# A change to a kernel

A Trainium2 kernel in raw Bass. Each change is traced through the code before it is run; then its result is given, and at the end why.

## The inputs

From the reference program:

~~~python
D_MODEL = 1024
BATCH = 1
SEQ = 256
DEPTH = 2
GRID_W = 64
CTX_LEN = 256
HEAD_DIM = 64
ATT_WIDTH = D_MODEL // 2
ML_WIDTH = D_MODEL // 4
POOL_WIDTH = D_MODEL - ATT_WIDTH - ML_WIDTH
MIX_WIDTH = ATT_WIDTH + ML_WIDTH + POOL_WIDTH
ATT_HEADS = ATT_WIDTH // HEAD_DIM
ATT_KV_HEADS = ATT_HEADS // 4
KV_WIDTH = ATT_KV_HEADS * HEAD_DIM
ML_HEADS = ML_WIDTH // HEAD_DIM
POOL_WINDOWS = (2, 4, 8, 16)
POOL_GROUPS = len(POOL_WINDOWS)
POOL_GROUP_DIM = POOL_WIDTH // POOL_GROUPS
N_GATES = 4 * ML_HEADS
IN_SPLITS = (ATT_WIDTH, KV_WIDTH, KV_WIDTH, ML_WIDTH, ML_WIDTH, ML_WIDTH, ML_WIDTH, N_GATES, POOL_WIDTH)
IN_WIDTH = sum(IN_SPLITS)
IN_OFFSETS = tuple(int(o) for o in np.cumsum(IN_SPLITS)[:-1])
D_FF = -(-8 * D_MODEL // (3 * 256)) * 256
Q_BLOCK = 128
CHUNK = 128
ROPE_THETA = 10000.0
EPS = 1e-6
F32 = jnp.float32
DEPTH_2 = 1
NORM_EPS = 1e-6
D_FF_2 = 2816
ATTN_HEAD_DIM = 64
ATTN_HEADS_PER_GROUP = 4
ATTN_GROUPS = ((128, 1), (512, 4), (2048, 16))
def setup_inputs(seed=0):
    out = dict(first_inputs(seed))
    for name, value in second_inputs(seed + 1).items():
        if name != "x":
            out[name + "_2"] = value
    return out
def setup_inputs(seed=0):
    import zlib
    import numpy as np
    out = dict(_drawn_inputs(seed))
    spreads = {}
    factors = {'q_norm': 8.0,
     'k_norm': 8.0,
     'ml_norm': 7.679,
     'gate_bias_2': 4.885,
     'rwkv_w2_2': 8.0,
     'rwkv_a0_2': 4.299,
     'rwkv_a2_2': 4.651,
     'rwkv_k_k_2': 5.367,
     'rwkv_k_a_2': 3.812,
     'rwkv_ln_w_2': 4.188,
     'rwkv_ln_b_2': 8.0,
     'ffn2_norm_2': 3.095}
    for name, (base, spread) in spreads.items():
        noise = np.random.default_rng([zlib.crc32(name.encode()), seed]).standard_normal(out[name].shape)
        drawn = base * np.exp(spread * noise) if base else spread * noise
        out[name] = jnp.asarray(drawn.astype(out[name].dtype))
    for name, factor in factors.items():
        out[name] = (out[name] * factor).astype(out[name].dtype)
    return out
~~~

## The kernel

This version passes the check below. Parts that the changes do not touch are left out, as marked.

~~~python
from contextlib import ExitStack
import numpy as np
import concourse.bass as bass
from concourse import mybir
F32 = mybir.dt.float32
F32R = mybir.dt.float32r
ALU = mybir.AluOpType
ACT = mybir.ActivationFunctionType
AX = mybir.AxisListType.X
P = 128
D = 1024
KT = D // P
T = 256
TA = 2 * T
HD = 64
DEPTH = 2
FF = 2816
FT = FF // P
ADA_UNITS, ADA_COLS = 24, 256
ADA_FIRST = 2 * D // ADA_COLS
# ... lines 21 to 30 left out
RING = 3
W_SLOTS = 3
AQ, MQ, MO, MK, AK, FM_TILES = 0, 4, 6, 8, 10, 11
MV, MG, AV, PP, TM = 0, 260, 276, 404, 660
TMA, TMB = 272, TM - AV
# ... lines 36 to 83 left out
        lo, hi = np.maximum(t - w // 2, 0), np.minimum(t + w // 2, T)
# ... lines 85 to 116 left out
CONSTS = constant_table()
COMMON = ("ident", "ones", "blockones", "fold")
# ... lines 119 to 125 left out
CONST_N = COMMON_N + max(ONE_N + COND_N, TWO_N)
# ... lines 127 to 131 left out
PAR_AT, PAR_N = column_map([(f"{n}{l}", k) for l in range(DEPTH) for n, k in PAR1] + PAR2)
# ... lines 133 to 141 left out
for _l in range(DEPTH):
# ... lines 143 to 164 left out
    for tt, (lo, hi) in ((0, a), (1, a), (0, b), (1, b), (2, a), (3, a), (2, b), (3, b)):
# ... lines 166 to 179 left out
UNITS, FIRST_OF_KIND = [], {}
# ... lines 181 to 184 left out
        FIRST_OF_KIND[name] = _count[kind]
    UNITS.append((name, i, COLUMNS[name][i], kind, _count[kind]))
    _count[kind] += 1
def load_all(name):
    for i in range(len(COLUMNS[name])):
        load_next(name, i)
ADA_STEPS = 13
# ... lines 192 to 201 stand in the diff
        for _x, (_p, _i) in enumerate(FILL_UNITS):
            if fill_split_step(_l, _x) == _n:
                load_next(f"{_p}{_l}", _i)
        if _l == 0 and 0 <= _n < ADA_STEPS:
            load_next("ada0", ADA_FIRST + _n)
# ... lines 207 to 209 left out
        for _i in range(_f):
# ... lines 211 to 217 left out
        for _i in range(len(COLUMNS[f"down{_l}_{_x}"])):
# ... lines 219 to 223 left out
for _n, _, _ in PHASES[[n for n, _, _ in PHASES].index("up2_0"):]:
    load_all(_n)
SPLIT_UNITS = [u for u, x in enumerate(UNITS) if x[3] == "split"]
RAW_UNITS = [u for u, x in enumerate(UNITS) if x[3] == "raw"]
GROUPS, FIRST_GROUP = [], {}
def groups(name, n, banks, act, dve, at=None):
    FIRST_GROUP[name] = len(GROUPS)
    for x in range(n):
        bank = (GROUPS[-1][0] + GROUPS[-1][1]) % 4 if GROUPS else 0
# ... lines 233 to 240 left out
for _l in range(DEPTH):
    groups(f"tma{_l}", 1, 4, 1, 1)
    for _i, (_tile, _full) in enumerate(FM_ORDER[:FILL_FROM]):
# ... lines 244 to 249 left out
for _i in range(6):
# ... lines 251 to 268 left out
for _u in SPLIT_UNITS:
    _n, _i = UNITS[_u][:2]
# ... lines 271 to 282 left out
    elif _n[:2] == "fm":
        _l = int(_n[2])
        _end = max(fill_group(_l, x) for x, p in enumerate(FILL[_l]) if p[:2] == ("fm", _i))
    elif _n[:3] == "tmb":
        _l = int(_n[3])
# ... lines 288 to 297 left out
for _s, _u in enumerate(SPLIT_UNITS):
    _n, _i = UNITS[_u][:2]
# ... lines 300 to 308 left out
NORMS = [(0, TA), (0, TA), (0, TA), (T, T)] + [(T, T)] * 5
LATE = {4: 5, 7: 7}
# ... lines 311 to 317 stand in the diff
    def __init__(self, eng, sem):
        self.eng, self.sem, self.n = eng, sem, 0
# ... lines 320 to 323 left out
def build(nc, dram, out):
    ctx = ExitStack()
    with ctx:
        def sb(name, *shape):
            return ctx.enter_context(nc.sbuf_tensor(name, [P, *shape], F32))
        def sem(name):
            return ctx.enter_context(nc.semaphore(name))
        xT = sb("xT", KT, TA)
# ... lines 332 to 337 left out
        const = sb("const", CONST_N)
        par = sb("par", PAR_N)
        mod = [sb(f"mod{x}", 48, 2) for x in range(DEPTH)]
        scl = [sb(f"scl{x}", 2, KT, 2) for x in range(DEPTH)]
        eps_col = sb("eps_col", 8)
        late_gain, late_root = sb("late_gain", KT), sb("late_root", KT)
        root_col = sb("root_col", 8)
# ... lines 345 to 348 left out
        H_IN = TM_AT + 4 * TM
# ... lines 350 to 365 left out
        h_in = over("h_in", H_IN, [KT, 2, TA])
# ... lines 367 to 380 left out
        ps = ctx.enter_context(nc.psum_tensor("ps", [P, 8, 512], F32))
        def K(name):
            at, n = CONST_AT[name]
            return const[:, at:at + n]
        def C(name, j=0, n=1, rows=slice(0, P)):
            at, _ = PAR_AT[name]
            return par[rows, at + j:at + j + n]
# ... lines 388 to 395 left out
        square = a(3 * TA).rearrange("p (b t) -> p b t", b=3)
        rstd = a(TA)
        stage_buf = a(2 * TA).rearrange("p (b n) -> p b n", b=2)
        proj = work[:, PROJ:TM_AT].rearrange("p (m t) -> p m t", t=TA)
        tm = work[:, TM_AT:H_IN].rearrange("p (k c) -> p k c", c=TM)
        par_in, const_in, first_in, x_in, second_in, lora2_in = (sem(f"{x}_in") for x in ("par", "const", "first", "x", "second", "lora2"))
        loaded = [sem(f"loaded{j}") for j in range(RING)]
        raw_done, unit_done = sem("raw_done"), sem("unit_done")
        w_high, w_low = sem("w_high"), sem("w_low")
        group_done, act_emptied, dve_emptied = sem("group_done"), sem("act_emptied"), sem("dve_emptied")
        chains = {e: sem(f"{e}_chain") for e in ("act", "dve", "pool")}
        stored = sem("stored")
        links = {}
        def link(ins):
            links["dve"](ins)
        def alink(ins):
            links["act"](ins)
        def load_unit(sp, u):
            name, i, cols, _, _ = UNITS[u]
            if GATES_AT <= u < GATES_AT + RING:
                sp.wait_ge(gates_done, (2 * KT - 2, 2 * KT - 2, 2 * KT)[u - GATES_AT])
            elif u >= RING:
                _, _, _, kind, x = UNITS[u - RING]
                if kind == "raw":
                    sp.wait_ge(raw_done, x + 1)
                else:
                    sp.wait_ge(w_low, x + 1)
            sp.dma_start(ring[:, u % RING, 0:cols], dram[f"w_{name}"][i, :, 0:cols]).then_inc(loaded[u % RING], 16)
# ... lines 424 to 428 left out
        def load_gate(sp, j):
            if j < 4:
                sp.wait_ge(w_low, UNITS[GATES_AT - (3, 3, 1, 1)[j]][4] + 1)
            else:
                sp.wait_ge(gates_done, j - 3)
            sp.dma_start(gate_raw[j % 4], dram["w_gates"][j]).then_inc(gate_in[j % 4], 16)
# ... lines 435 to 457 left out
        def act_split(act, upto):
            while split_upto["act"] < min(upto, len(SPLIT_UNITS)):
                s = split_upto["act"]
                u = SPLIT_UNITS[s]
                cols = UNITS[u][2]
                act.wait_ge(loaded[u % RING], 16 * (u // RING + 1))
                if HAD[s] is not None:
                    kind, count = RELEASE[HAD[s]]
                    act.wait_ge(group_done if kind == "group" else unit_done, count)
                act.activation(slots[SLOT[s]][:, 0, 0:cols], ring[:, u % RING, 0:cols], ACT.Copy).then_inc(w_high, 1)
                split_upto["act"] += 1
        def dve_split(dve, upto):
            while split_upto["dve"] < min(upto, len(SPLIT_UNITS)):
                s = split_upto["dve"]
                u = SPLIT_UNITS[s]
                cols = UNITS[u][2]
                dve.wait_ge(w_high, s + 1)
                dve.tensor_tensor(slots[SLOT[s]][:, 1, 0:cols], ring[:, u % RING, 0:cols], slots[SLOT[s]][:, 0, 0:cols],
                                  ALU.subtract).then_inc(w_low, 1)
                split_upto["dve"] += 1
        def pe_weights(pe, s):
            pe.wait_ge(w_low, s + 1)
        def pe_group(pe, g):
            if (b := BEFORE[g]) is not None:
                if ACT_EMPTIED[b]:
                    pe.wait_ge(act_emptied, ACT_EMPTIED[b])
                if DVE_EMPTIED[b]:
                    pe.wait_ge(dve_emptied, DVE_EMPTIED[b])
            return GROUPS[g][0]
# ... lines 487 to 490 left out
        def token_tile(pe, o, s, at, cols, high, low, first, final):
            pe.matmul(o, high, slots[SLOT[s]][:, 0, at:at + cols], start=first, stop=False)
            pe.matmul(o, high, slots[SLOT[s]][:, 1, at:at + cols], start=False, stop=False)
            return pe.matmul(o, low, slots[SLOT[s]][:, 0, at:at + cols], start=False, stop=final)
        def pe_residual(pe, phase, h, c0, n, kt, norm=None, order=None, first=0, late=None):
            s0, g0 = FIRST_OF_KIND[phase], FIRST_GROUP[phase]
# ... lines 497 to 520 left out
        def dve_residual(dve, phase, c0, n, gates, norm=None):
            s0, g0 = FIRST_OF_KIND[phase], FIRST_GROUP[phase]
# ... lines 523 to 543 left out
        def act_residual(act, phase, c0, n, norm=None):
            s0, g0 = FIRST_OF_KIND[phase], FIRST_GROUP[phase]
            kt = FFN_PARTS[int(phase[4])][int(phase[6])] if phase[:4] == "down" else KT
            for m in range(KT):
                if m < KT - 1 or norm is None:
                    act_split(act, s0 + ((m + 1) * kt - 1) // TPU + 1 + AHEAD)
                if norm is not None:
# ... lines 551 to 556 left out
                    if norm in UNSCALED:
                        act.activation(h_lat[:, m, 0, :], xT[:, m, T:TA], ACT.Copy, scale=gain_of(norm, m)).then_inc(h_high, 1)
            if norm is not None:
                act_split(act, s0 + (KT * kt - 1) // TPU + 1 + AHEAD + (norm == 6))
        norm_sq, norm_add, norm_sum, norm_rt, norm_x = (sem(f"norm_{x}") for x in ("sq", "add", "sum", "rt", "x"))
        h_high, h_low = sem("h_high"), sem("h_low")
        x_ready = sem("x_ready")
        def act_square(act, r, m):
            c0, n = NORMS[r]
            if r and m == 0:
                act.wait_ge(norm_sum, SUMS_DONE[r - 1])
            elif m >= 3 and r == 0:
                act.wait_ge(first_add, m - 2)
            elif m >= 3:
                act.wait_ge(norm_add, ADDS * (SUMS[r] - 1) + m - 2)
            at = square_at(r, m)
            ins = act.activation(square[:, at, 0:n], xT[:, m, c0:c0 + n], ACT.Square, scale=1.0 / 32)
            if r == 4:
                ins = act.activation(square[:, at, T:TA], xT[:, m, T:TA], ACT.Square, scale=late_root[:, m:m + 1])
            ins.then_inc(norm_sq, 1)
# ... lines 577 to 580 left out
        def pool_sums(pool, r):
            n = norm_width(r)
            for m in range(1, KT - 1):
# ... lines 584 to 586 left out
                pool.tensor_tensor(square[:, 0, 0:n], square[:, 0, 0:n], square[:, square_at(r, m), 0:n], ALU.add).then_inc(norm_add, 1)
        first_add = sem("first_add")
        def dve_first_sums(dve):
            for m in range(1, KT):
                dve.wait_ge(norm_sq, m + 1)
# ... lines 592 to 611 stand in the diff
                                   start=(at == 0 and tt == 0), stop=(at > 0), skip_group_check=True)
            mm.then_inc(norm_sum, 1)
            if r == 1:
                pe_ada_fold(pe, ADA_GAP)
        def pe_spread(pe, r):
            tiles = NORMS[r][1] // P
            pe.wait_ge(norm_rc, COLUMN_NORMS.index(r) + 1)
            for tt in range(tiles):
                mm = pe.matmul(ps[:, 4 + tt // 2, tt * P:(tt + 1) * P], root_col[:, tt:tt + 1].broadcast_to([P, P]), K("ident"),
                               start=True, stop=True)
                if tt % 2:
                    mm.then_inc(norm_bc, 1)
# ... lines 624 to 634 stand in the diff
            pe.matmul(ps[:, 5, 0:n], K("ones"), square[:, 0, 0:n], start=True, stop=False)
            pe.wait_ge(norm_sq, KT * SUMS[r] + KT)
            pe.matmul(ps[:, 5, 0:n], K("ones"), square[:, square_at(r, KT - 1), 0:n], start=False, stop=True).then_inc(norm_sum, 1)
        def act_root_ready(act):
            act.activation(eps_col[:, 2:3], eps_col[:, 0:1], ACT.Sqrt)
        def act_root(act, r):
            _, n = NORMS[r]
            act.wait_ge(norm_sum, SUMS_DONE[r])
            root, width = (root_col, n // P) if r in COLUMN_NORMS else (rstd, n)
            act.activation(root[:, 0:width], ps[:, 5, 0:width], ACT.Sqrt, bias=eps_col[:, 0:1]).then_inc(norm_rt, 1)
        root_row = sem("root_row")
        def act_root_row(act):
            act.wait_ge(norm_bc, SPREAD[6] + 1)
            act.activation(rstd[:, 0:T], ps[:, 4, 0:T], ACT.Copy).then_inc(root_row, 1)
        def norm_pieces(r):
            return [(s * T, s * T + T) for s in range(NORMS[r][1] // T)]
# ... lines 651 to 654 left out
        def dve_norm(dve, r, dst, scale, low=None, before=None):
            c0, n = NORMS[r]
            dve.wait_ge(norm_rt, SUMS[r] + 1)
            if r in COLUMN_NORMS:
                roots = [ps[:, 4 + lo // T, lo:hi] for lo, hi in norm_pieces(r)]
                dve.reciprocal(root_col[:, 0:n // P], root_col[:, 0:n // P]).then_inc(norm_rc, 1)
            else:
                roots = [rstd[:, lo:hi] for lo, hi in norm_pieces(r)]
                link(dve.reciprocal(rstd[:, 0:n], rstd[:, 0:n]))
            if before is not None:
                before()
            if r == 6:
                roots = [rstd[:, 0:T]]
                dve.wait_ge(root_row, 1)
            per = n // T
            def low_part(m):
                h, shift = low
                for x, (lo, hi) in enumerate(norm_pieces(r)):
                    dve.wait_ge(h_high, H_DONE[r] + m * per + x + 1)
                    src, high, o = dst(m, lo, hi), h[:, m, 0, lo:hi], h[:, m, 1, lo:hi]
                    if shift is None:
                        ins = dve.tensor_tensor(o, src, high, ALU.subtract)
# ... lines 677 to 683 stand in the diff
                        if m == 0 and r in COLUMN_NORMS:
                            dve.wait_ge(norm_bc, SPREAD[r] + x + 1)
                        dve.scalar_tensor_tensor(out=dst(m, lo, hi), in0=xT[:, m, c0 + lo:c0 + hi], scalar=scale(m, x),
                                                 in1=roots[x], op0=ALU.mult, op1=ALU.mult).then_inc(norm_x, 1)
                if first is not None and m == 0:
                    dve_split(dve, first + 1)
                    low_part(0)
                elif m >= 1 and low is not None and (first is None or m > 1):
                    low_part(m - 1)
                if first is not None and m == 2:
                    dve_split(dve, first + 2)
        def act_high(act, r, src, h, shift):
            for m in range(KT):
                for x, (lo, hi) in enumerate(norm_pieces(r)):
                    act.wait_ge(norm_x, NORM_X[r] + m * (NORMS[r][1] // T) + x + 1)
                    if shift is None:
                        ins = act.activation(h[:, m, 0, lo:hi], src(m, lo, hi), ACT.Copy)
# ... lines 701 to 708 stand in the diff
            return late_gain[:, m:m + 1] if norm == 4 else C("mix_norm" if norm == 6 else "ffn2_norm", m)
        def dve_late_gains(dve):
            dve.tensor_tensor(late_gain[:, :], C("final_norm", 0, KT), C("ffn1_norm", 0, KT), ALU.mult)
            link(dve.tensor_scalar(late_root[:, :], C("final_norm", 0, KT), 1.0 / 32, None, ALU.mult))
        def dve_late_low(dve, norm, m):
            dve.wait_ge(h_high, H_DONE[UNSCALED[norm]] + m + 1)
            dve.scalar_tensor_tensor(out=h_lat[:, m, 1, :], in0=xT[:, m, T:TA], scalar=gain_of(norm, m), in1=h_lat[:, m, 0, :],
                                     op0=ALU.mult, op1=ALU.subtract).then_inc(h_low, 1)
        late_v, late_rt, up_scaled = sem("late_v"), sem("late_rt"), sem("up_scaled")
        def act_late_root(act, norm):
            if norm == 4:
                act.wait_ge(norm_sum, SUMS_DONE[4])
                act.activation(rstd[:, T:TA], ps[:, 5, 0:T], ACT.Sqrt, bias=eps_col[:, 0:1])
                act.activation(square[:, 0, 0:T], ps[:, 5, 0:T], ACT.Identity, scale=EPS, bias=eps_col[:, 3:4]).then_inc(norm_rt, 1)
# ... lines 723 to 726 left out
        def dve_late_root(dve, norm):
            dve.wait_ge(norm_rt, SUMS[norm] + 1)
            if norm == 4:
                dve.tensor_tensor(rstd[:, 0:T], ps[:, 5, T:TA], square[:, 0, 0:T], ALU.add).then_inc(late_v, 1)
# ... lines 731 to 736 left out
        def pe_h_tile(pe, r, k):
            pe.wait_ge(h_low, H_DONE[r] + (k + 1) * (NORMS[r][1] // T))
        def scaled_in(m, lo, hi):
            return proj[:, m, lo:hi]
# ... lines 741 to 755 left out
        def pe_ffn(pe, r, norm, next_norm):
            hidden, h, n, c0 = ffn_operands(r)
            for x, f in enumerate(FFN_PARTS[r]):
                up = f"up{r}_{x}"
                for i in range(f):
# ... lines 761 to 775 left out
                    if r == 1 and i == 0:
                        pe_weights(pe, s + 1)
                        second = pe_group(pe, g + 1)
# ... lines 779 to 833 left out
        def dve_ffn(dve, r, gates, next_norm):
            hidden, _, n, c0 = ffn_operands(r)
            for x, f in enumerate(FFN_PARTS[r]):
                up = f"up{r}_{x}"
                for i in range(f):
# ... lines 839 to 854 left out
                    dve.tensor_tensor(hidden[:, i, 1, :], t, hidden[:, i, 0, :], ALU.subtract).then_inc(h_gated, 1)
# ... lines 856 to 858 left out
        cond_ready, ada_rows, ada_cols = (sem(f"ada_{x}") for x in ("cond", "rows", "cols"))
        ADA_FOLD = 256
        ADA_GAP = ADA_FIRST + ADA_STEPS
        ADA_GAP_BANKS = (7, 6, 7)
        FIRST_SUM = 5
        def ada_products(pe, x, bank):
            w = raw_unit(pe, x)
            for k in range(KT):
                g = k % 4
                mm = pe.matmul(ps[32 * g:32 * g + 32, bank, 0:ADA_COLS], cond[:, k, :], w[:, k * ADA_COLS:(k + 1) * ADA_COLS],
                               start=(k < 4), stop=(k >= 4), tile_position=(0, 32 * g), skip_group_check=True)
            mm.then_inc(raw_done, 1)
        def ada_row(x):
            return (stage_buf if x < ADA_UNITS else square)[:, x % 2, 0:ADA_COLS]
        def ada_fold(pe, x, i):
            for m in range(2):
                at = ADA_FOLD + 4 * i + 2 * m
                mm = pe.matmul(ps[:, 7, at:at + 2], ada_row(x)[:, m * P:(m + 1) * P], K("fold")[:, 0:2], start=True, stop=True)
            return mm
        def take_ada(act, x, bank):
            act.wait_ge(raw_done, x + 1)
            act.activation(ada_row(x), ps[:, bank, 0:ADA_COLS], ACT.Copy).then_inc(ada_rows, 1)
# ... lines 881 to 916 stand in the diff
            if x in (ADA_GAP - 1, ADA_UNITS - 1, ADA_UNITS + ADA_FIRST - 1):
                mm.then_inc(ada_cols, 1)
# ... lines 919 to 933 left out
        def pool_ada(pool):
# ... lines 935 to 937 left out
            pool.wait_ge(h_low, H_DONE[1] + PIECES[1])
            for n in range(2 * units):
# ... lines 940 to 950 left out
                pool.tensor_tensor(p_sum[:, x % 2, :], w[:, 0:ADA_COLS], w[:, ADA_COLS:2 * ADA_COLS], ALU.add).then_inc(p_acc, 1)
# ... lines 952 to 964 left out
        def dve_mod(dve, layer, first):
            lo, hi = (0, ADA_TILES) if first else (ADA_TILES, 48 if layer else 2 * ADA_GAP)
            at = ADA_FOLD
            link(dve.tensor_tensor(mod[layer][:, lo:hi, :], ps[:, 7, at + 2 * lo:at + 2 * hi].rearrange("p (m s) -> p m s", s=2),
                                   C(f"b_ada{layer}", lo, hi - lo).unsqueeze(2).broadcast_to([P, hi - lo, 2]), ALU.add))
            part, i, name = (1, 0, "norm_mix") if first else (4, 1, "norm_ffn")
            link(dve.scalar_tensor_tensor(out=scl[layer][:, i], in0=mod[layer][:, part * KT:(part + 1) * KT, :], scalar=1.0,
                                          in1=C(f"{name}{layer}", 0, 8).unsqueeze(2).broadcast_to([P, KT, 2]),
                                          op0=ALU.add, op1=ALU.mult))
# ... lines 974 to 980 stand in the diff
        def unit_tokens(layer, full):
            return (0, TA) if full or layer < DEPTH - 1 else (T, T)
        def fm_out(layer, i, m):
# ... lines 984 to 1004 stand in the diff
                pe_group(pe, FIRST_GROUP[f"fm{layer}_{i}"])
                pe_weights(pe, s)
                for m in range(2):
                    for k in range(KT):
                        mm = weight_tile(pe, fm_out(layer, i, m), s, (m * KT + k) * P, P, h_in[:, k, 0, c0:c0 + n],
# ... lines 1010 to 1012 left out
                mm.then_inc(group_done, 1)
# ... lines 1014 to 1037 left out
        def evacuate_project(eng, copy, mine, split, layer, me, gate_rows):
            s0, g = FIRST_OF_KIND[f"fm{layer}"], FIRST_GROUP[f"tma{layer}"]
# ... lines 1040 to 1065 left out
        def pe_fill(pe, layer, x):
# ... lines 1067 to 1072 left out
            for k in range(k0, k1):
# ... lines 1074 to 1077 left out
                else:
                    tok = slice(m * P, (m + 1) * P)
# ... lines 1080 to 1145 left out
                act.wait_ge(qk_ss, QK_SUMS[layer])
            return act.activation(qk_sq[:, 0:n], src, ACT.Square, scale=0.125)
# ... lines 1148 to 1154 stand in the diff
            act.activation(qk_scale[:, 4], sums[:, 4], ACT.Sqrt, bias=eps_col[:, 0:1]).then_inc(qk_rt, 1)
        def dve_rot_gain(dve, layer):
            for x, name in enumerate(("q_norm", "k_norm")):
                ins = dve.tensor_scalar(rot_gain[x], K("rot1"), C(f"{name}{layer}"), None, ALU.mult)
            link(ins)
        def dve_qk_tile(dve, layer, step):
# ... lines 1161 to 1168 left out
            dve.tensor_tensor(a, a, t, ALU.add).then_inc(qk_r, 1)
        def dve_qk_scales(dve, layer):
# ... lines 1171 to 1174 left out
            dve.tensor_copy(key_rows, qk_scale[:, 4].rearrange("p t b -> p (t b)").unsqueeze(2).broadcast_to([P, 8, HD])).then_inc(qk_kb, 1)
# ... lines 1176 to 1195 left out
        def pe_attention(pe, layer):
# ... lines 1197 to 1200 left out
            for i in range(n + 2):
# ... lines 1202 to 1210 left out
                if i == 1:
                    pe_readout(pe, layer)
# ... lines 1213 to 1220 stand in the diff
                    if p >= 2:
                        pe.wait_ge(at_out, base // 2 + p - 1)
                    for s in range(nk // P):
                        for b in range(2):
                            mm = pe.matmul(ps[64 * b:64 * b + 64, p % 2, 0:P], tm[:, s, AV + 64 * b:AV + 64 * b + 64],
                                           probsT[(2 * p + b) % 4][:, s * P:(s + 1) * P], start=(s == 0), stop=(s == nk // P - 1),
                                           skip_group_check=True)
                            if s == nk // P - 1:
                                mm.then_inc(at_o, 1)
                if 1 <= i <= n:
                    for x in (2 * i - 2, 2 * i - 1):
                        pe.wait_ge(at_p, base + x + 1)
                        if x >= 2:
                            pe.wait_ge(at_pt, base + x - 1)
# ... lines 1235 to 1241 stand in the diff
            n = len(units)
            for i in range(n + 5):
# ... lines 1244 to 1247 left out
                if i < n:
# ... lines 1249 to 1252 left out
                    act.activation(probs[i % 4][:, 0:nk], ps[:, score_bank(i), 0:nk], ACT.Exp, scale=qk_scale[:, j, qt, b:b + 1],
                                   bias=at_small[:, 1, i:i + 1], accum_out=at_small[:, 2, i:i + 1]).then_inc(at_exp, 1)
# ... lines 1255 to 1297 left out
        def pe_pool_means(pe, layer):
            last = FIRST_GROUP[f"out{layer}"] - 1
            pe.wait_ge(act_emptied, ACT_EMPTIED[last])
            for seg in pool_segments(layer):
                for g in range(4):
                    b = 64 * (g % 2)
                    for s in range(2):
                        mm = pe.matmul(ps[b:b + 64, seg, (g // 2) * T:(g // 2 + 1) * T],
                                       tm[:, 2 * seg + s, PP + 64 * g:PP + 64 * g + 64],
                                       K("band")[:, (s * 4 + g) * T:(s * 4 + g + 1) * T], start=(s == 0), stop=(s == 1),
                                       skip_group_check=True)
# ... lines 1309 to 1390 left out
        def pe_mlstm(pe, layer):
# ... lines 1392 to 1402 left out
            def sums(h):
# ... lines 1404 to 1412 left out
                                           vones[:, s, h, :], start=(s == src[0]), stop=(s == src[-1]))
                mm.then_inc(ml_num, 1)
# ... lines 1415 to 1425 stand in the diff
                hh = 4 * layer + h
                b = 64 * (h % 2)
# ... lines 1428 to 1562 left out
        def dve_mlstm(dve, layer):
# ... lines 1564 to 1577 left out
            def outputs(h):
                hh = 4 * layer + h
                dve.wait_ge(ml_num, hh + 1)
                both = ps[:, 2:4, 0:260].rearrange("p d (t c) -> p d t c", c=65)[:, :, t0:4]
# ... lines 1582 to 1623 left out
            dve.tensor_tensor(hsum[:, t0:4], hnum[:, 0, t0:4], hnum[:, 1, t0:4], ALU.add).then_inc(ml_hsum, 1)
# ... lines 1625 to 1630 left out
            dve.wait_ge(ml_rt, layer + 1)
            link(dve.reciprocal(hss[:, 1, 0:nn], hss[:, 1, 0:nn]))
# ... lines 1633 to 1639 stand in the diff
        def dve_readout(dve, layer):
            c0, _ = unit_tokens(layer, False)
# ... lines 1642 to 1692 left out
        def pe_qkv(pe):
            s0, g0 = FIRST_OF_KIND["qk"], FIRST_GROUP["qk"]
# ... lines 1695 to 1715 left out
            for c in range(2):
                bank = pe_group(pe, FIRST_GROUP["v"] + c)
                for k in range(KT):
# ... lines 1719 to 1721 left out
                    for tt in range(2):
                        tok = slice(tt * P, (tt + 1) * P)
# ... lines 1724 to 1856 left out
        def act_dilated(act, step):
            if step < len(S_UNITS):
# ... lines 1859 to 1862 left out
                act.activation(s_probs[step % 2][:, 0:w], s_masked[:, 0:w], ACT.Exp, scale=0.125,
                               bias=s_small[:, 1, step:step + 1], accum_out=s_small[:, 2, step:step + 1]).then_inc(at_exp, 1)
# ... lines 1865 to 1910 left out
        def act_second(act):
            first = FIRST_OF_KIND["rkv"]
# ... lines 1913 to 2550 left out
        def pe_rwkv_out(pe):
            s0, g0 = FIRST_OF_KIND["rwkv_out"], FIRST_GROUP["rwkv_out"]
# ... lines 2553 to 2575 left out
        def dve_attn_up(dve, i):
            g = FIRST_GROUP["attn_up"] + i
            dve.wait_ge(gate_taken, 2 * RW_GROUPS)
            dve.wait_ge(group_done, g + 1)
            dve.tensor_tensor(ya[:, 2 * i:2 * i + 2, :], two(ps[:, GROUPS[g][0], :]), gate_out[0][:, 2 * i:2 * i + 2, :], ALU.mult)\
                .then_inc(dve_emptied, 1)
        def dve_merge(dve):
            dve_attn_up(dve, 2)
            dve_attn_up(dve, 3)
            for i in range(4):
                g = FIRST_GROUP["rwkv_out"] + i
                dve.wait_ge(group_done, g + 1)
# ... lines 2588 to 2590 left out
                dve.tensor_tensor(y, y, ya[:, 2 * i:2 * i + 2, :], ALU.add).then_inc(mg_sum, 1)
# ... lines 2592 to 2601 left out
        def scale_of(layer, i, both):
            return lambda m, x: scl[layer][:, i, m, (x if both else 1):(x if both else 1) + 1]
        def shift_of(layer, part, both):
            return lambda m, x: mod[layer][:, part * KT + m, (x if both else 1):(x if both else 1) + 1]
        def plain(name):
            return lambda m, x: C(name, m)
        OUT_ORDER = [4, 5, 6, 7, 0, 1, 2, 3]
# ... lines 2609 to 2615 stand in the diff
                pe_mlstm(pe, layer)
                pe_attention(pe, layer)
# ... lines 2618 to 2621 left out
            pe_second(pe)
            pe_rwkv(pe)
# ... lines 2624 to 2645 stand in the diff
                act_residual(act, f"out{layer}", c0, n, norm=2 * layer + 1)
                act_root(act, 2 * layer + 1)
                if layer == 0:
                    act_high(act, 1, scaled_both, h_both, shift_of(0, 3, True))
# ... lines 2650 to 2652 left out
            act.dma_start(const[:, COMMON_N:COMMON_N + TWO_N], dram["const2"]).then_inc(second_in, 16)
# ... lines 2654 to 2665 left out
        def _(dve):
            links["dve"] = Chain(dve, chains["dve"])
            dve.memset(eps_col[:, 0:1], EPS)
# ... lines 2669 to 2685 stand in the diff
                dve_residual(dve, f"out{layer}", c0, n, gate_of(layer, 2))
                if layer == 0:
                    dve_norm(dve, 1, scaled_both, scale_of(0, 1, True), (h_both, shift_of(0, 3, True)))
# ... lines 2689 to 2704 left out
        def _(pool):
            links["pool"] = Chain(pool, chains["pool"])
            pool.wait_ge(first_in, 16)
# ... lines 2708 to 2714 left out
            pool.wait_ge(second_in, 16)
# ... lines 2716 to 2718 left out
            pool_sums(pool, 8)
        @block.sync
# ... lines 2721 to 2731 stand in the diff
                        load_gate(sp, j)
                load_unit(sp, u)
            for m in range(0, KT, 4):
                sp.wait_ge(norm_x, NORM_X[8] + m + 4)
                sp.dma_start(out[:, m:m + 4, :], h2[:, m:m + 4, :]).then_inc(stored, 16)
            sp.wait_ge(stored, 32)
# ... lines 2738 to 2751 left out
def layout(i):
# ... lines 2753 to 2785 left out
    par = np.zeros((P, PAR_N), np.float32)
# ... lines 2787 to 2810 left out
    const = np.concatenate([CONSTS[k] for k in COMMON + BLOCK1], 1)
    const2 = np.concatenate([CONSTS[k] for k in BLOCK2], 1)
    lora2 = np.concatenate([wa2, g2[:P], g2b], 1)
    return {"par": par, "const": const, "const2": const2, "lora2": lora2, "x": x, **{f"w_{k}": v for k, v in w.items()}}
def kernel(**inputs):
# ... lines 2816 to 2818 left out
    arrays, dram = {}, {}
    for name, a in layout(inputs).items():
        arrays[f"{name}_dram"] = a = np.ascontiguousarray(a, dtype=np.float32)
        dram[name] = nc.dram_tensor(f"{name}_dram", a.shape, F32, kind="ExternalInput").ap()
# ... lines 2823 to 2827 left out
~~~

## The check

Each version is built for the chip and then run in the instruction-level simulator with its race detector on. The run must end, and the outputs must be finite and agree with the reference within bounds. A version can fail by a data race, a semaphore race, a deadlock, NaN or inf, wrong values, a read of memory that it has not written, or a refusal by the build. The simulator fills memory that was never written with NaN and refuses most reads of bytes that still belong to an earlier tile.

## Change 1, to the kernel above

~~~diff
--- before.py
+++ after.py
@@ -192,10 +192,13 @@
 ADA_TILES_1 = 20
 def ada_at_tile(t):
     return range(min(ADA_FIRST, t * ADA_FIRST // ADA_TILES_1), min(ADA_FIRST, (t + 1) * ADA_FIRST // ADA_TILES_1))
-for _i in range(ADA_FIRST):
+ADA_ORDER = [_part * KT // 2 + _j for _j in range(KT // 2) for _part in range(2)]
+load_all("tma0")
+for _i in ADA_ORDER:
     load_next("ada0", _i)
 for _l in range(DEPTH):
-    load_all(f"tma{_l}")
+    if _l:
+        load_all(f"tma{_l}")
     for _i in range(FILL_FROM):
         load_next(f"fm{_l}", _i)
     for _n in range(-1, STEPS):
@@ -311,7 +314,7 @@
 UNSCALED = {**LATE, 6: "six"}
 SUMS = [0, 1, 2, 3, 4, None, 5, 6, 7]
 ADDS = KT - 2
-COLUMN_NORMS = [1, 2, 3, 6, 8]
+COLUMN_NORMS = [0, 1, 2, 3, 6, 8]
 SPREAD = [sum(NORMS[x][1] // T for x in COLUMN_NORMS if x < r) for r in range(len(NORMS))]
 SUMS_DONE = [sum(x is not None for x in SUMS[:r + 1]) for r in range(len(SUMS))]
 class Chain:
@@ -592,20 +595,12 @@
                 if m >= 2:
                     dve.wait_ge(first_add, m - 1)
                 dve.tensor_tensor(square[:, 0, :], square[:, 0, :], square[:, square_at(0, m), :], ALU.add).then_inc(first_add, 1)
-        def pe_first_sum(pe):
-            pe.wait_ge(first_add, KT - 1)
-            pe.matmul(ps[:, 5, :], K("ones"), square[:, 0, :], start=True, stop=True).then_inc(norm_sum, 1)
         norm_rc, norm_bc = sem("norm_rc"), sem("norm_bc")
-        def pe_idle(pe, n, bank):
-            for _ in range(n):
-                pe.matmul(ps[:, bank, 0:P], K("ident"), K("ident"), start=True, stop=True)
         def pe_column_sums(pe, r):
             tiles = NORMS[r][1] // P
             pe.wait_ge(norm_add, ADDS * SUMS[r])
             for at in (0, square_at(r, KT - 1)):
                 if at:
-                    if r in (2, 3):
-                        pe_idle(pe, 6, 6)
                     pe.wait_ge(norm_sq, KT * SUMS[r] + KT)
                 for tt in range(tiles):
                     mm = pe.matmul(ps[:, 5, tt:tt + 1], square[:, at, tt * P:(tt + 1) * P], K("ones")[:, 0:1],
@@ -624,11 +619,7 @@
         def pe_square_sums(pe, r):
             if r in COLUMN_NORMS:
                 pe_column_sums(pe, r)
-                if r in (2, 3):
-                    pe_idle(pe, 4, 6)
                 pe_spread(pe, r)
-                if r in (2, 3):
-                    pe_idle(pe, 14, 6)
                 return
             n = norm_width(r)
             pe.wait_ge(norm_add, ADDS * SUMS[r])
@@ -677,7 +668,7 @@
                     else:
                         ins = dve.scalar_tensor_tensor(out=o, in0=src, scalar=shift(m, x), in1=high, op0=ALU.add, op1=ALU.subtract)
                     ins.then_inc(h_low, 1)
-            first = FIRST_OF_KIND[f"tma{r // 2}"] if r in (0, 2) else None
+            first = FIRST_OF_KIND["tma1"] if r == 2 else None
             for m in range(KT + 1):
                 if m < KT:
                     for x, (lo, hi) in enumerate(norm_pieces(r)):
@@ -701,8 +692,6 @@
                     else:
                         ins = act.activation(h[:, m, 0, lo:hi], src(m, lo, hi), ACT.Identity, bias=shift(m, x))
                     ins.then_inc(h_high, 1)
-                if r == 0 and m == 0:
-                    act_split(act, FIRST_OF_KIND["tma0"] + 2)
                 if r == 1 and 1 <= m + 1 < len(ADA_GAP_BANKS):
                     take_ada(act, ADA_GAP + m + 1, ADA_GAP_BANKS[m + 1])
         def gain_of(norm, m):
@@ -881,36 +870,92 @@
         def pe_warm(pe, n):
             for _ in range(n):
                 pe.matmul(ps[:, 0, 0:COND_N], const[:, cond_at:cond_at + P], const[:, cond_at:cond_at + COND_N], start=True, stop=True)
-        def pe_ada(pe):
+        ada_pair = sem("ada_pair")
+        first_shift, first_scale = (mod[0][:, part * KT:(part + 1) * KT, :] for part in range(2))
+        def pe_first_unit(pe, x):
+            ada_products(pe, x, 6)
+        def pe_first_fold(pe, x):
+            pe.wait_ge(ada_rows, x + 1)
+            mm = ada_fold(pe, x, ADA_ORDER[x])
+            if x % 2:
+                mm.then_inc(ada_pair, 1)
+        def pe_first_norm(pe):
+            pe.wait_ge(first_add, KT - 1)
+            for tt in range(TA // P):
+                mm = pe.matmul(ps[:, 5, tt:tt + 1], square[:, 0, tt * P:(tt + 1) * P], K("ones")[:, 0:1],
+                               start=(tt == 0), stop=True, skip_group_check=True)
+            mm.then_inc(norm_sum, 1)
+            pe_spread(pe, 0)
+        def pe_first(pe):
             pe.wait_ge(cond_ready, 2)
             pe_warm(pe, 3)
-            for x in range(ADA_FIRST + 1):
-                if x < ADA_FIRST:
-                    if x >= 2:
-                        pe.wait_ge(ada_rows, x - 1)
-                    ada_products(pe, x, 4 + 2 * (x % 2))
-                if x == 0:
-                    pe.wait_ge(const_in, 16)
-                else:
-                    pe.wait_ge(ada_rows, x)
-                    mm = ada_fold(pe, x - 1, x - 1)
-                    if x == ADA_FIRST:
-                        mm.then_inc(ada_cols, 1)
-                if x < ADA_FIRST - 1:
-                    pe_warm(pe, 9 if x == RING - 1 else 1)
-                if x == FIRST_SUM:
-                    pe_first_sum(pe)
-        def act_ada(act):
-            for x in range(ADA_FIRST):
-                if x == RING:
-                    act.wait_ge(x_in, 16)
-                for m in {RING: range(4), RING + 1: range(4, KT)}.get(x, ()):
-                    act_square(act, 0, m)
-                if x == RING + 1:
-                    act_root_ready(act)
-                if x == FIRST_SUM + 1:
-                    act_root(act, 0)
-                take_ada(act, x, 4 + 2 * (x % 2))
+            pe.wait_ge(const_in, 16)
+            pe_warm(pe, 14)
+            pe_first_unit(pe, 0)
+            pe_first_fold(pe, 0)
+            pe_first_unit(pe, 1)
+            pe_first_fold(pe, 1)
+            pe_first_norm(pe)
+            bank = pe_group(pe, FIRST_GROUP["tma0"])
+            for j in range(1, KT // 2):
+                pe_first_unit(pe, 2 * j)
+                pe_tma_rows(pe, 0, bank, 2 * j - 2)
+                pe_first_fold(pe, 2 * j)
+                pe_first_unit(pe, 2 * j + 1)
+                pe_tma_rows(pe, 0, bank, 2 * j - 1)
+                pe_first_fold(pe, 2 * j + 1)
+            pe_tma_rows(pe, 0, bank, KT - 2)
+            pe_tma_rows(pe, 0, bank, KT - 1)
+        def act_first(act):
+            act.wait_ge(cond_ready, 2)
+            act_root_ready(act)
+            act_split(act, 2)
+            for m in range(KT):
+                act.wait_ge(x_in, 16 if m < KT // 2 else 32)
+                act_square(act, 0, m)
+            take_ada(act, 0, 6)
+            act_root(act, 0)
+            take_ada(act, 1, 6)
+            for j in range(KT // 2):
+                act_first_high(act, 2 * j)
+                if j < KT // 2 - 1:
+                    take_ada(act, 2 * j + 2, 6)
+                act_first_high(act, 2 * j + 1)
+                if j < KT // 2 - 1:
+                    take_ada(act, 2 * j + 3, 6)
+                if j == KT // 2 - 2:
+                    act_split(act, FIRST_OF_KIND["fm0"] + 1)
+        def act_first_high(act, m):
+            for x, (lo, hi) in enumerate(norm_pieces(0)):
+                act.wait_ge(norm_x, 2 * m + x + 1)
+                act.activation(h_in[:, m, 0, lo:hi], scaled_in(m, lo, hi), ACT.Identity, bias=first_shift[:, m, x:x + 1])\
+                    .then_inc(h_high, 1)
+        def dve_first(dve):
+            dve_split(dve, 2)
+            dve_first_sums(dve)
+            dve.wait_ge(norm_rt, 1)
+            dve.reciprocal(root_col[:, 0:TA // P], root_col[:, 0:TA // P]).then_inc(norm_rc, 1)
+            for j in range(KT // 2):
+                pair = slice(2 * j, 2 * j + 2)
+                dve.wait_ge(ada_pair, j + 1)
+                both = lambda v: v.rearrange("p (a m) s -> p a m s", a=2)[:, :, pair, :]
+                sums = ps[:, 7, ADA_FOLD:ADA_FOLD + 4 * KT].rearrange("p (m s) -> p m s", s=2)
+                link(dve.tensor_tensor(both(mod[0][:, 0:2 * KT, :]), both(sums),
+                                       both(C("b_ada0", 0, 2 * KT).unsqueeze(2).broadcast_to([P, 2 * KT, 2])), ALU.add))
+                link(dve.scalar_tensor_tensor(out=scl[0][:, 0, pair, :], in0=first_scale[:, pair, :], scalar=1.0,
+                                              in1=C("norm_mix0", 2 * j, 2).unsqueeze(2).broadcast_to([P, 2, 2]),
+                                              op0=ALU.add, op1=ALU.mult))
+                for m in (2 * j, 2 * j + 1):
+                    for x, (lo, hi) in enumerate(norm_pieces(0)):
+                        if m == 0:
+                            dve.wait_ge(norm_bc, x + 1)
+                        dve.scalar_tensor_tensor(out=scaled_in(m, lo, hi), in0=xT[:, m, lo:hi], scalar=scl[0][:, 0, m, x:x + 1],
+                                                 in1=ps[:, 4 + x, lo:hi], op0=ALU.mult, op1=ALU.mult).then_inc(norm_x, 1)
+                for m in (2 * j, 2 * j + 1):
+                    for x, (lo, hi) in enumerate(norm_pieces(0)):
+                        dve.wait_ge(h_high, 2 * m + x + 1)
+                        dve.scalar_tensor_tensor(out=h_in[:, m, 1, lo:hi], in0=scaled_in(m, lo, hi), scalar=first_shift[:, m, x:x + 1],
+                                                 in1=h_in[:, m, 0, lo:hi], op0=ALU.add, op1=ALU.subtract).then_inc(h_low, 1)
         def pe_ada_fold(pe, x):
             pe.wait_ge(ada_rows, x + 1)
             mm = ada_fold(pe, x, x % ADA_UNITS)
@@ -974,7 +1019,7 @@
         last_gates = sem("last_gates")
         def dve_last_gates(dve):
             lo, n = 2 * ADA_GAP, 48 - 2 * ADA_GAP
-            dve.wait_ge(ada_cols, 3)
+            dve.wait_ge(ada_cols, 2)
             dve.tensor_tensor(mod[0][:, lo:, :], ps[:, 7, ADA_FOLD + 2 * lo:ADA_FOLD + 96].rearrange("p (m s) -> p m s", s=2),
                                    C("b_ada0", lo, n).unsqueeze(2).broadcast_to([P, n, 2]), ALU.add).then_inc(last_gates, 1)
             dve.wait_ge(last_gates, 1)
@@ -984,21 +1029,24 @@
             _, n = unit_tokens(layer, FM_ORDER[i][1])
             bank = GROUPS[FIRST_GROUP[f"fm{layer}_{i}"]][0]
             return ps[:, bank + m, 0:n] if n == TA else ps[:, bank, m * n:(m + 1) * n]
+        def pe_tma_rows(pe, layer, bank, k):
+            s = FIRST_OF_KIND[f"tma{layer}"] + 2 * k // KT
+            if k % (KT // 2) == 0:
+                pe_weights(pe, s)
+            pe_h_tile(pe, 2 * layer, k)
+            for tt in range(4):
+                tok = slice(tt * P, (tt + 1) * P)
+                mm = token_tile(pe, ps[:, bank + tt, 0:TMA], s, k % (KT // 2) * TMA, TMA, h_in[:, k, 0, tok],
+                                h_in[:, k, 1, tok], k == 0, k == KT - 1)
+            if k == KT // 2 - 1:
+                mm.then_inc(unit_done, 1)
+            if k == KT - 1:
+                mm.then_inc(group_done, 1)
         def pe_project(pe, layer):
-            s0, g = FIRST_OF_KIND[f"tma{layer}"], FIRST_GROUP[f"tma{layer}"]
-            bank = pe_group(pe, g)
-            for k in range(KT):
-                s = s0 + 2 * k // KT
-                if k % (KT // 2) == 0:
-                    pe_weights(pe, s)
-                pe_h_tile(pe, 2 * layer, k)
-                for tt in range(4):
-                    tok = slice(tt * P, (tt + 1) * P)
-                    mm = token_tile(pe, ps[:, bank + tt, 0:TMA], s, k % (KT // 2) * TMA, TMA, h_in[:, k, 0, tok],
-                                    h_in[:, k, 1, tok], k == 0, k == KT - 1)
-                if k == KT // 2 - 1:
-                    mm.then_inc(unit_done, 1)
-            mm.then_inc(group_done, 1)
+            if layer:
+                bank = pe_group(pe, FIRST_GROUP[f"tma{layer}"])
+                for k in range(KT):
+                    pe_tma_rows(pe, layer, bank, k)
             for i, (tile, full) in enumerate(FM_ORDER[:FILL_FROM]):
                 c0, n = unit_tokens(layer, full)
                 s = FIRST_OF_KIND[f"fm{layer}"] + i
@@ -1148,7 +1196,7 @@
         def act_qk_roots(act, layer):
             act.wait_ge(qk_ss, QK_SUMS[layer + 1])
             if layer == 0:
-                act.wait_ge(ada_cols, 2)
+                act.wait_ge(ada_cols, 1)
             sums = ps[:, 7, QK_AT:QK_AT + 40].rearrange("p (m t b) -> p m t b", t=4, b=2)
             t0 = ml_tiles(layer)[0]
             act.activation(qk_scale[:, 0:4, t0:4], sums[:, 0:4, t0:4], ACT.Sqrt, bias=eps_col[:, 0:1])
@@ -1213,8 +1261,6 @@
                 if i >= 2:
                     p = i - 2
                     nk = units[2 * p][3]
-                    if i >= n:
-                        pe_idle(pe, 6 if i == n else 4, 2)
                     pe.wait_ge(at_pt, base + 2 * p + 2)
                     if p == 0:
                         pe.wait_ge(ml_mixed, layer + 1)
@@ -1235,7 +1281,6 @@
                         for s in range(units[x][3] // P):
                             mm = pe.transpose(ps[:, 6 + x % 2, s * P:(s + 1) * P], probs[x % 4][:, s * P:(s + 1) * P], K("ident"))
                         mm.then_inc(at_t, 1)
-            pe_idle(pe, 6, 2)
             pe.wait_ge(at_out, base // 2 + n)
         def act_attention(act, layer):
             units, base = attention_units(layer), AT_BASE[layer]
@@ -1415,11 +1460,7 @@
             if layer == 0:
                 pe_fill(pe, 0, 0)
             pe.wait_ge(first_in, 16)
-            if layer:
-                pe_idle(pe, 10, 7)
             running_max(0, 0)
-            if layer:
-                pe_idle(pe, 18, 7)
             pe_fill(pe, layer, EARLY[layer] - 1)
             running_max(0, 1)
             for h in range(4):
@@ -1633,7 +1674,7 @@
             hs = hsum[:, t0:4].rearrange("p t h v -> p (t h) v")
             dve.tensor_tensor(hs, hs, hss[:, 1, 0:nn].unsqueeze(2).broadcast_to([P, nn, 64]), ALU.mult)
             if layer == 0:
-                dve.wait_ge(ada_cols, 2)
+                dve.wait_ge(ada_cols, 1)
                 dve_mod(dve, 0, False)
             dve.drain().then_inc(ml_hn, 1)
             dve_pool_mix(dve, layer)
@@ -2609,7 +2650,7 @@
         block = ctx.enter_context(nc.Block())
         @block.tensor
         def _(pe):
-            pe_ada(pe)
+            pe_first(pe)
             for layer in range(DEPTH):
                 c0, n = unit_tokens(layer, False)
                 pe_project(pe, layer)
@@ -2624,22 +2665,19 @@
             pe_merge(pe)
             pe_merged_first(pe)
             pe_residual(pe, "w_o", merged, 0, T, KT, norm=7, first=2)
-            pe_idle(pe, 12, 6)
             pe_ffn(pe, 3, 7, 8)
         @block.scalar
         def _(act):
             links["act"] = Chain(act, chains["act"])
             act.wait_ge(par_in, 16)
             act.activation(cond[:, :, 0:2], C("cond", 0, 16).rearrange("p (k s) -> p k s", s=2), ACT.Silu).then_inc(cond_ready, 1)
-            act_ada(act)
+            act_first(act)
             for layer in range(DEPTH):
                 c0, n = unit_tokens(layer, False)
                 if layer:
                     act_root(act, 2 * layer)
                     act_split(act, FIRST_OF_KIND[f"tma{layer}"] + 2)
-                else:
-                    act_split(act, FIRST_OF_KIND["tma0"] + 1)
-                act_high(act, 2 * layer, scaled_in, h_in, shift_of(layer, 0, True))
+                    act_high(act, 2, scaled_in, h_in, shift_of(1, 0, True))
                 evacuate_project(act, act_copy(act), act_emptied, act_split, layer, 0, act_gate_rows)
                 act_mlstm(act, layer)
                 act_attention(act, layer)
@@ -2669,17 +2707,15 @@
             dve.memset(eps_col[:, 1:2], GN_EPS)
             dve.memset(eps_col[:, 3:4], EPS * EPS)
             dve.memset(cond[:, :, 2:32], 0.0).then_inc(cond_ready, 1)
-            dve_first_sums(dve)
+            dve_first(dve)
+            def second_conditioning():
+                dve.wait_ge(ada_cols, 3)
+                dve_mod(dve, 1, False)
+                dve_mod(dve, 1, True)
             for layer in range(DEPTH):
                 c0, n = unit_tokens(layer, False)
-                def before(layer=layer):
-                    if layer == 0:
-                        dve.wait_ge(ada_cols, 1)
-                    else:
-                        dve.wait_ge(ada_cols, 4)
-                        dve_mod(dve, 1, False)
-                    dve_mod(dve, layer, True)
-                dve_norm(dve, 2 * layer, scaled_in, scale_of(layer, 0, True), (h_in, shift_of(layer, 0, True)), before)
+                if layer:
+                    dve_norm(dve, 2, scaled_in, scale_of(1, 0, True), (h_in, shift_of(1, 0, True)), second_conditioning)
                 evacuate_project(dve, dve_copy(dve), dve_emptied, dve_split, layer, 1, dve_gate_rows)
                 dve_mlstm(dve, layer)
                 dve_attention(dve, layer)
@@ -2721,11 +2757,13 @@
         def _(sp):
             sp.dma_start(par[:, :], dram["par"]).then_inc(par_in, 16)
             load_unit(sp, 0)
+            load_unit(sp, 1)
+            for x in range(2):
+                sp.dma_start(xT[:, x * KT // 2:(x + 1) * KT // 2, :].rearrange("p k t -> p (k t)"),
+                             dram["x"][:, x * KT // 2 * TA:(x + 1) * KT // 2 * TA]).then_inc(x_in, 16)
             sp.dma_start(const[:, 0:COMMON_N], dram["const"][:, 0:COMMON_N]).then_inc(const_in, 16)
-            for u in range(1, len(UNITS)):
-                if u == RING:
-                    sp.dma_start(xT[:, :, :].rearrange("p k t -> p (k t)"), dram["x"]).then_inc(x_in, 16)
-                if u == RAW_UNITS[ADA_FIRST - 1] + 4:
+            for u in range(2, len(UNITS)):
+                if u == RAW_UNITS[ADA_FIRST - 1] + 2:
                     sp.dma_start(const[:, COMMON_N:COMMON_N + ONE_N], dram["const"][:, COMMON_N:COMMON_N + ONE_N]).then_inc(first_in, 16)
                 if u == GATES_AT:
                     for j in range(2 * KT):
~~~

### Trace

1. Hunks in order.
- Load order: `load_all("tma0")` moves ahead of ada0, and ada0 follows `ADA_ORDER`.
- `COLUMN_NORMS` gains 0: `SPREAD`, `root_col`, banks 4 and 5.
- `pe_first_sum` and `pe_idle` go, along with the idle matmuls into banks 6, 2 and 7.
- `dve_norm` and `act_high` drop their r == 0 split cases.
- `pe_ada`/`act_ada` become `pe_first`, `act_first`, `dve_first`: bank 6 products, bank 7 folds, bank 5 sums, bank 4/5 spread, `stage_buf`, `mod[0]`, `scl[0]`, `h_in`, and semaphores `ada_rows`, `ada_pair`, `norm_*`, `h_*`.
- Three `ada_cols` waits fall by one, and so does the layer 1 wait (4 to 3).
- `pe_tma_rows` is split out of `pe_project`.
- Engine bodies call the new functions.
- SP loads x in two DMAs, both on `x_in`, before const; `first_in` moves by two units.

2. Fold order. `ADA_ORDER` is [part*4 + j], giving 0, 4, 1, 5, 2, 6, 3, 7. Fold x = 1 uses i = 4, so `at` is 256+16 and 256+18, which are tiles 8 and 9. Pair j = 0 in DVE reads tiles 0, 1 and 8, 9 through `both(sums)`. For j = 3, i is 3 and 7: tiles 6, 7 and 14, 15. The indices agree, and `b_ada0` uses the same view.

3. Ring. Units 0 and 1 are the split tma0 units; unit 2 is the first raw unit. Unit 3 reuses slot 0 and waits on `w_low` 1. ACT runs `act_split(act, 2)` and DVE `dve_split(dve, 2)` early, each needing only `loaded` and `w_high`. Unit 4 waits on `w_low` 2, unit 5 on `raw_done` 1. No cycle closes here.

4. Do `ada_cols` counts still match? The old first increment came from `if x == ADA_FIRST: mm.then_inc(ada_cols, 1)`, which is removed. The remaining three come at the ends of the gap, of layer 0 and of layer 1's first part. Waits of 1, 2 and 3 match them. DVE no longer needs the removed event because `ada_pair` replaces it.

5. x load. SP issues two DMAs back to back, each `.then_inc(x_in, 16)`, and ACT executes `act.wait_ge(x_in, 16 if m < KT // 2 else 32)`. Can 16 be met before the first half has landed? The Trainium skill's page "DMA: Bandwidth & Descriptors" says that two DMAs in flight sharing one semaphore let the later one's early engine completions fill the earlier count. Nothing orders the second DMA after the first. On silicon the wait of 16 is unsound for m = 0..3; the wait of 32 is sound. This is a timing-dependent semaphore race, kept for the ranking.

6. Startup of the three engines, by hand. PE:
`pe_first_unit(pe, 0)` writes bank 6 and raises `raw_done` to 1.
`pe_first_fold(pe, 0)` waits on `ada_rows` 1.
`pe_first_unit(pe, 1)` raises `raw_done` to 2.
`pe_first_fold(pe, 1)` executes `pe.wait_ge(ada_rows, x + 1)`, which is 2.
Only after it does `pe_first_norm(pe)` run, whose last sum matmul carries `mm.then_inc(norm_sum, 1)`.

7. ACT: after the root warm-up, the splits and eight squares, it runs
`take_ada(act, 0, 6)`: wait `raw_done` 1, then `ada_rows` becomes 1.
`act_root(act, 0)`: `act.wait_ge(norm_sum, SUMS_DONE[r])`.
`take_ada(act, 1, 6)`: would make `ada_rows` 2.
`SUMS_DONE[0]` counts the non-None entries of `SUMS[:1]`, which is [0], so it is 1. The wait is for `norm_sum` >= 1.

8. Can anything else satisfy either wait? `norm_sum` is incremented by PE in `pe_first_norm`, in `pe_column_sums` and in the row form of `pe_square_sums`; all are PE instructions. The first in PE's stream is `pe_first_norm`, behind fold 1. `ada_rows` is incremented in `take_ada`, an ACT function; its second call is behind `act_root`. The later `take_ada` calls, as in `act_high` for r == 1, are further behind on ACT. Pool's `pool_ada` waits for `h_low` at `H_DONE[1] + PIECES[1]`, far past this point, so it cannot help.

9. Is DVE able to break it? `dve_first` finishes the sums (`first_add` reaches 7), then waits on `norm_rt` 1, which `act_root` produces. It touches neither `ada_rows` nor `norm_sum`. The cycle is therefore PE at `ada_rows` >= 2, ACT at `norm_sum` >= 1, with DVE waiting behind ACT. It holds whatever the DMA timing, because each engine's instruction stream meets its own wait first. The old code avoided it: at x == 5 PE summed after fold 4, while ACT placed `act_root` at x == 6, after take 5.

10. Remaining places. Bank 6 reuse: products for unit 1 come after fold 0's wait on `ada_rows` 1, so ACT's read is over. Bank 7: fold 2 follows `pe_tma_rows(..., 0)`, which waits for `h_low` 2, after DVE's pair 0 read of bank 7. Pair 1 is the same with row 2 waiting for `h_low` 6. `stage_buf` row 0 is rewritten by take 2 only after `raw_done` 3, by which time fold 0 has completed, since matmuls complete in program order.

11. Bank 5: `act_root` reads columns 0..3 and DVE's reciprocal waits for `norm_rt`; the spread into banks 4 and 5 waits for `norm_rc`, so the read precedes the overwrite. Columns 1..3 with `start=False` find bits cleared by the first matmul and overwrite. These would be sound, but they lie beyond the block in step 9.

12. Weighing. The shared `x_in` count in step 5 depends on DMA timing and on how strictly the detector treats two DMAs from one queue; it is met earlier but is only possible. The crossed waits of steps 6 to 9 are certain on every schedule: fold 1 needs the second `take_ada`, which sits behind a root that needs the sum PE issues after fold 1. The forecast is a hang at startup, with the semaphore race as the alternative report.

Verdict before the run: it deadlocks (chance of passing: 3 in 100).

### Result

The version failed with a semaphore race.

~~~text
SemaphoreRace: Activation (I-13970) waits for semaphore $103 x_in >= 16, which can be met by SP (I-20325) (incremented it to 16) and also by SP (I-20326) (incremented it to 32): on hardware the wait may pass after either.
~~~

## Trying a fix

Step 5: I-20325 and I-20326 are SP's two x loads, raising $103 x_in to 16 and 32; Activation's I-13970 waits for 16 before the first-half squares. Each load needs its own semaphore. The crossed waits of steps 6 to 9 also need mending, by taking row 1 before the root.

~~~diff
--- before.py
+++ after.py
@@ -403,4 +403,5 @@
         tm = work[:, TM_AT:H_IN].rearrange("p (k c) -> p k c", c=TM)
         par_in, const_in, first_in, x_in, second_in, lora2_in = (sem(f"{x}_in") for x in ("par", "const", "first", "x", "second", "lora2"))
+        x_rest_in = sem("x_rest_in")
         loaded = [sem(f"loaded{j}") for j in range(RING)]
         raw_done, unit_done = sem("raw_done"), sem("unit_done")
@@ -912,9 +913,9 @@
             act_split(act, 2)
             for m in range(KT):
-                act.wait_ge(x_in, 16 if m < KT // 2 else 32)
+                act.wait_ge(x_in if m < KT // 2 else x_rest_in, 16)
                 act_square(act, 0, m)
             take_ada(act, 0, 6)
+            take_ada(act, 1, 6)
             act_root(act, 0)
-            take_ada(act, 1, 6)
             for j in range(KT // 2):
                 act_first_high(act, 2 * j)
@@ -2761,5 +2762,5 @@
             for x in range(2):
                 sp.dma_start(xT[:, x * KT // 2:(x + 1) * KT // 2, :].rearrange("p k t -> p (k t)"),
-                             dram["x"][:, x * KT // 2 * TA:(x + 1) * KT // 2 * TA]).then_inc(x_in, 16)
+                             dram["x"][:, x * KT // 2 * TA:(x + 1) * KT // 2 * TA]).then_inc((x_in, x_rest_in)[x], 16)
             sp.dma_start(const[:, 0:COMMON_N], dram["const"][:, 0:COMMON_N]).then_inc(const_in, 16)
             for u in range(2, len(UNITS)):
~~~

Each x semaphore now has one incrementing DMA and a full wait of 16. ACT gives `ada_rows` 2 before it waits for `norm_sum`, so fold 1, the sums and the root can follow in turn. One more semaphore is allocated, which should fit. The remaining risk is another fault in the new startup, such as a left-out wait that assumed `x_in` covered all of x, or a buffer overlap hidden by this early report. Chance of passing: 77 in 100.

The patched version passed the check.

The pass confirms that each x wait has one source and that the startup finishes in the simulator; the patched version was not run on a chip. The semaphore split cures the reported race and keeps the early start on the first half. A semaphore for each load is one cure and not the only one: with both loads on `x_in`, a wait for 32 before the first square would also be sound, but it would give up that early start. Moving the second take ahead of `act_root(act, 0)` gives up only the change's ACT order there, since PE still issues the sums after fold 1. No run tested that hunk alone.

## Why change 1 failed

The deciding rule comes from the message and from the Trainium skill's page "DMA: Bandwidth & Descriptors": two DMAs in flight on one semaphore can fill a count before the first has fully landed. A chip would be harmed too, since `act_square` could read part of `xT[:, 0]` before it arrives. The earlier kernel loaded all of xT with a single DMA and one increment, so its wait for 16 was unambiguous.

The trace in hindsight. Step 5 cited the right rule. Step 12 went wrong: it called the race "met earlier but is only possible" and put the hang first. It made the report depend on DMA timing and on how strictly the detector treats two DMAs from one queue. The message reports the wait because either SP increment "can" meet it on hardware, which follows from two unordered DMAs and needs no observed bad timing.

The printed order also settled which comes first. In `act_first` the `x_in` waits precede `take_ada(act, 0, 6)` and `act_root(act, 0)`. PE cannot reach its blocked `ada_rows` >= 2 until the first take has run.

The cycle of steps 6 to 9 holds by the code, but no run showed the hang. The patched version does not have it, since `take_ada(act, 1, 6)` now stands before `act_root(act, 0)`: that take needs only `raw_done` 2, which PE raises ahead of fold 1. The counts of steps 2 to 4 and 10 hold. Two descriptions do not, though neither bears on the result. Step 4 puts the first remaining `ada_cols` increment at the end of the gap, but `ADA_GAP - 1` is unit 20, the last before the gap; `ADA_UNITS - 1`, unit 23, ends it. Step 1 says that `first_in` moves by two units, but only the offset in the code falls by two: `RAW_UNITS[ADA_FIRST - 1]` goes from 7 to 9, so the load still stands before unit 11.

To carry over. When one DMA is split into several on one semaphore, check whether any wait asks for less than the total of those in flight. If an ambiguous wait and a hang are found, rank the ambiguous wait first where its engine reaches it before it is blocked, since an ambiguous wait is reported without a bad timing.
